# A change to a kernel

A Trainium2 kernel in Tile. Each change is traced through the code before it is run; then its result is given, and at the end why.

## The inputs

From the reference program:

~~~python
D_MODEL = 1024
BATCH = 1
SEQ = 4096
DEPTH = 1
N_META = 16
D_MIX = D_MODEL
HEAD_DIM = 64
D_FOX = D_MIX // 2
D_RWKV = D_MIX - D_FOX
H_FOX = D_FOX // HEAD_DIM
H_RWKV = D_RWKV // HEAD_DIM
RANK_W = 64
RANK_A = 64
Q_BLOCK = 128
NORM_EPS = 1e-6
GN_EPS = 64e-5
NEG_INF = -1e30
FOX_SIZES = (D_FOX, D_FOX, D_FOX, H_FOX, D_FOX)
RWKV_SIZES = (D_RWKV, D_RWKV, D_RWKV, RANK_W, RANK_A, D_RWKV)
D_FOX_IN = sum(FOX_SIZES)
D_RWKV_IN = sum(RWKV_SIZES)
D_IN = D_FOX_IN + D_RWKV_IN
D_SHIFT = 3 * D_RWKV + RANK_W + RANK_A
kernel_name = "hymba_fox_rwkv7_hybrid_block"
_drawn_inputs = setup_inputs
def setup_inputs(seed: int = 0) -> dict:
    key = jax.random.key(seed)
    ks = jax.random.split(key, 20)
    nrm = jax.random.normal
    x = nrm(ks[0], (BATCH, SEQ, D_MODEL), jnp.float32)
    meta = nrm(ks[1], (N_META, D_MODEL), jnp.float32)
    norm_w = 1.0 + 0.1 * nrm(ks[2], (DEPTH, D_MODEL), jnp.float32)
    w_in = nrm(ks[3], (DEPTH, D_MODEL, D_IN), jnp.float32) * D_MODEL ** -0.5
    b_f = jax.random.uniform(ks[4], (DEPTH, H_FOX), jnp.float32, 1.0, 5.0)
    mu_shift = jax.random.uniform(ks[5], (DEPTH, D_SHIFT), jnp.float32)
    w0 = jax.random.uniform(ks[6], (DEPTH, D_RWKV), jnp.float32, -7.0, -1.0)
    w_up = 0.5 * nrm(ks[7], (DEPTH, RANK_W, D_RWKV), jnp.float32) * RANK_W ** -0.5
    a0 = 0.5 * nrm(ks[8], (DEPTH, D_RWKV), jnp.float32)
    a_up = 0.5 * nrm(ks[9], (DEPTH, RANK_A, D_RWKV), jnp.float32) * RANK_A ** -0.5
    k_k = 0.85 + 0.05 * nrm(ks[10], (DEPTH, D_RWKV), jnp.float32)
    k_a = 1.0 + 0.05 * nrm(ks[11], (DEPTH, D_RWKV), jnp.float32)
    r_k = 0.1 * nrm(ks[12], (DEPTH, H_RWKV, HEAD_DIM), jnp.float32)
    gn_w = 1.0 + 0.1 * nrm(ks[13], (DEPTH, D_RWKV), jnp.float32)
    gn_b = 0.02 * nrm(ks[14], (DEPTH, D_RWKV), jnp.float32)
    w_out = nrm(ks[15], (DEPTH, D_MIX, D_MODEL), jnp.float32) * D_MIX ** -0.5
    final_norm_w = 1.0 + 0.1 * nrm(ks[16], (D_MODEL,), jnp.float32)
    return {"x": x, "meta": meta, "norm_w": norm_w, "w_in": w_in, "b_f": b_f,
            "mu_shift": mu_shift, "w0": w0, "w_up": w_up, "a0": a0, "a_up": a_up,
            "k_k": k_k, "k_a": k_a, "r_k": r_k, "gn_w": gn_w, "gn_b": gn_b,
            "w_out": w_out, "final_norm_w": final_norm_w}
def setup_inputs(seed=0):
    import zlib
    import numpy as np
    out = dict(_drawn_inputs(seed))
    spreads = {}
    factors = {'w_up': 7.347, 'gn_b': 7.808}
    for name, (base, spread) in spreads.items():
        noise = np.random.default_rng([zlib.crc32(name.encode()), seed]).standard_normal(out[name].shape)
        drawn = base * np.exp(spread * noise) if base else spread * noise
        out[name] = __import__('jax').numpy.asarray(drawn.astype(out[name].dtype))
    for name, factor in factors.items():
        out[name] = (out[name] * factor).astype(out[name].dtype)
    return out
~~~

## The kernel

This version passes the check below. Parts that the changes do not touch are left out, as marked.

~~~python
import math
from contextlib import ExitStack
import concourse.bass as bass
import concourse.tile as tile
from concourse import mybir
from concourse._compat import with_exitstack
F32 = mybir.dt.float32
F32R = mybir.dt.float32r
F16 = mybir.dt.float16
BF16 = mybir.dt.bfloat16
AF = mybir.ActivationFunctionType
ALU = mybir.AluOpType
PSUM = bass.MemoryType.PSUM
DRAM = bass.MemoryType.DRAM
P = 128
D = 1024
KT = D // P
N_META = 16
HD = 64
NB = 256
C = 32
KAPPA = math.exp(-0.5)
NORM_EPS = 1e-6
GN_EPS = 64e-5
D_FOX = 512
COL_Q, COL_K, COL_V, COL_FL, COL_ZF = 0, 512, 1024, 1536, 1544
COL_R = 2056
COL_ZR = COL_R + 3 * 512 + 128
NRG = 13
U_SCALE = 2.0 ** 10
W_SCALE = 2.0 ** 15
UNSCALE = 1.0 / (U_SCALE * W_SCALE)
QK_SCALE = 2.0 ** 10
PR = (300000, 290000, 295000, 100000, 3000, 97000, 100000, 3000)
NREST = 26
SEG = 1024
CH = 1024
NHL, NSP, NHT = 5, 7, 9
PE_SHARE, PE_LATE = 20, 33
HEADS = (4, 5, 0, 1, 2, 3, 6, 7)
POOL_SHARE = 100
FILL = 1.0
PASS_OF = (2, 2, 1, 3)
QM = 12
PSTEP, WAIT = 4, 4
AHEAD = 4
RATE = 0.265
LEAD = 6
LAG = 6
PARTS = ((0, 0), (0, 1), (1, 0))
P_SHIFT = 15 * math.log(2.0)
class Ordered:
    def __init__(self, tc, eng):
        self.tc, self.eng, self.mode, self.last = tc, eng, None, None
        self.info = mybir.DependencyInfo(mybir.DependencyClass.NoSync, mybir.DependencyReason.DATA)
    def __getattr__(self, name):
        f = getattr(self.eng, name)
        if self.mode is None or name in ("dma_start", "dma_start_transpose"):
            return f
        def call(*args, **kw):
            r = f(*args, **kw)
            if self.mode == "note":
                self.last = r.ins
            elif self.last is not None:
                self.tc.add_manual_dep(r.ins, self.last.name, self.info, reason="order")
            return r
        return call
@with_exitstack
def hymba_kernel(ctx: ExitStack, tc, x, meta, norm_w, w_in, b_f, mu_shift, w0, w_up, a0, a_up,
                 k_k, k_a, r_k, gn_w, gn_b, w_out, final_norm_w, out, stop_after=None):
    nc = tc.nc
    SEQ = x.shape[0]
    T = SEQ + N_META
    NFULL = SEQ // NB
    NT = SEQ // P
    TP = SEQ + P
    G, SP = nc.gpsimd, nc.sync
    V, A, PE = (Ordered(tc, e) for e in (nc.vector, nc.scalar, nc.tensor))
    def order(mode):
        V.mode = A.mode = PE.mode = mode
    def mm(o, l, r, start=True, stop=True):
        PE.matmul(o, lhsT=l, rhs=r, start=start, stop=stop)
    def acc(o, pairs):
        n = o.shape[-1]
        for k, (l, r) in enumerate(pairs):
            mm(o, l, r, k == 0, k == 23)
            if k % QM == QM - 1 and (n == NB or k == 23):
                yield QM * n / NB * (1 if n == NB else 24 / QM) / 48
    def bc(ap, shape):
        return ap.to_broadcast(shape)
    const = ctx.enter_context(tc.tile_pool(name="const", bufs=1, side="left"))
    dram = ctx.enter_context(tc.tile_pool(name="dram", bufs=1, space=DRAM))
    NBLK = NFULL + 1
    u_d = [dram.tile([P, 2, KT, NB], F16, name=f"u_d{b}") for b in range(NBLK)]
    yr_d = dram.tile([4, P, TP], F32, name="yr_d")
    ident = const.tile([P, P], F32, name="ident")
    G.memset(ident, 1.0)
    G.affine_select(out=ident, in_=ident, pattern=[[-1, P]], compare_op=ALU.is_equal, fill=0.0,
                    base=0, channel_multiplier=1)
    tri = const.tile([P, P], F32, name="tri")
    G.memset(tri, 1.0)
    G.affine_select(out=tri, in_=tri, pattern=[[1, P]], compare_op=ALU.is_ge, fill=0.0,
                    base=0, channel_multiplier=-1)
    onesb = const.tile([P, 2], BF16, name="onesb")
    G.memset(onesb, 1.0)
    blk = const.tile([P, P], F32, name="blk")
# ... lines 107 to 109 left out
    epsv = const.tile([P, 2], F32, name="epsv")
    G.memset(epsv[:, 0:1], GN_EPS)
    G.memset(epsv[:, 1:2], P_SHIFT)
    half = const.tile([P, 2], F32, name="half")
# ... lines 114 to 117 left out
    nw = const.tile([P, KT], F32, name="nw")
    SP.dma_start(nw, norm_w[0].rearrange("(k p) -> p k", p=P))
    def prep_weights(pools, ranges, WU, n_out, nb_out=None, width=P, wu=None):
        wpool, (wps, wtag), eng, wb, dq = pools
        off = 0
        pieces = []
# ... lines 124 to 129 left out
        def load(off, cols):
            n = sum(m for (_, m) in cols)
            wst = wpool.tile([P, KT, width], F32, tag=f"wst{width}", name="wst", bufs=wb)
            a = 0
            for (c0, m) in cols:
                dq().dma_start(wst[:, :, a:a + m], w_in[0, :, c0:c0 + m].rearrange("(k p) n -> p k n", p=P))
                a += m
            return wst
        for (off, cols) in pieces:
            wst = load(off, cols)
            for _ in range(WAIT):
                yield 1
            if WU is None:
                WU = wu()
# ... lines 144 to 151 left out
            pss = wps.tile([P, 2], F32, tag=wtag, name="pss")
# ... lines 153 to 156 left out
            ss = wpool.tile([P, 2], F32, tag="ss", name="ss")
            sc = wpool.tile([P, 2], F32, tag="sc", name="sc")
# ... lines 159 to 168 left out
            psb = wps.tile([P, 2, 256], F32, tag=wtag, name="psb")
# ... lines 170 to 179 left out
            A.activation(WU[:, 0, :, off:off + n], wst[:, :, :n], AF.Copy)
            V.tensor_tensor(out=WU[:, 1, :, off:off + n], in0=wst[:, :, :n], in1=WU[:, 0, :, off:off + n],
                            op=ALU.subtract)
            yield 1
    blocks = [(b, b * NB, NB) for b in range(NFULL)] + [(NFULL, SEQ, N_META)]
    def h_rows(t0, n):
        res = []
        if t0 < N_META:
            k = min(n, N_META - t0)
            res.append((0, k, meta[t0:t0 + k, :]))
        a = max(t0, N_META)
        if a < t0 + n:
            res.append((a - t0, t0 + n - a, x[a - N_META:t0 + n - N_META, :]))
        return res
    NJ = NT + 1
    qk_d = [dram.tile([5, P, TP], F16, name=f"qk_d{p}") for p in range(4)]
    v_d = [dram.tile([TP, 2 * P], F16, name=f"v_d{p}") for p in range(4)]
    zf_d = [dram.tile([TP, P], F32, name=f"zf_d{p}") for p in range(4)]
    zr_d = dram.tile([4, P, TP], F32, name="zr_d")
    c_d = dram.tile([8, TP], F32, name="c_d")
    yf_d = dram.tile([SEQ, D_FOX], F32, name="yf_d")
    hp_d = dram.tile([SEQ, D], F32, name="hp_d")
    p_d = dram.tile([NRG, P, TP], F32, name="p_d")
    blk2h = const.tile([P, 2], F32, name="blk2h")
# ... lines 204 to 206 left out
    scs = const.tile([P, 4, 2, 2], F32, name="scs")
    ls = ctx.enter_context(ExitStack())
    wp1 = ls.enter_context(tc.tile_pool(name="wp1", bufs=4, side="left"))
    fi = ls.enter_context(tc.tile_pool(name="fi", bufs=2, side="left"))
    f1 = ls.enter_context(tc.tile_pool(name="f1", bufs=2, side="left"))
    ps_in = ctx.enter_context(tc.tile_pool(name="ps_in", bufs=2, space=PSUM, side="left"))
    with ExitStack() as rs:
        def rpool(name, bufs, **kw):
            return rs.enter_context(tc.tile_pool(name=name, bufs=bufs, side="right", **kw))
# ... lines 216 to 222 left out
        nR = wr.tile([P, 14], F32, name="nR")
        s1 = wr.tile([P, 14], F32, name="s1")
        s2 = wr.tile([P, 14], F32, name="s2")
        wunit = lambda pool: pool.tile([P, 2, KT, 256], F16, tag="w", name="wu")
        with ExitStack() as st0:
            xp = st0.enter_context(tc.tile_pool(name="xp", bufs=2, side="right"))
            wprep = st0.enter_context(tc.tile_pool(name="wprep", bufs=2, side="right"))
            xts = {}
            def load_x(bi):
                b, t0, n = blocks[bi]
                xts[bi] = []
                for s in range(-(-n // P)):
                    m = min(P, n - s * P)
                    xt = xp.tile([P, D], F32, tag="xt", name="xt", bufs=5)
                    if m < P:
                        V.memset(xt, 0.0)
                    for (o, k, src) in h_rows(t0 + s * P, m):
                        (A if bi < 2 else SP).dma_start(xt[o:o + k, :], src)
                    xts[bi].append(xt)
            def make_u(bi):
# ... lines 243 to 245 left out
                u = (fi if bi < 2 else xp).tile([P, 2, KT, NB], F16, tag="u", name="u")
                for s, xt in enumerate(xts.pop(bi)):
                    xs = xp.tile([P, 2, D], F16, tag="xs", name="xs")
                    ss = xp.tile([P, 1], F32, tag="xss", name="xss")
                    rst = xp.tile([P, 1], F32, tag="xrs", name="xrs")
# ... lines 251 to 264 left out
            muT = wr.tile([P, NRG], F32, name="muT")
            SP.dma_start(muT, mu_shift[0].rearrange("(g p) -> p g", p=P))
            wR = []
            def prep_R(j, q=A):
                n = min(256, NRG * P - j * 256)
                wR.append(wunit(wp1 if j < 3 else wp2))
                g = slice(2 * j, 2 * j + n // P)
                c0 = COL_R + 256 * j
                pools = (wprep, (ps_mm, "mm"), V if j == 0 else G, 2, lambda: q)
                ranges, width = ([(c0, P), (c0 + P, P)], P) if j == 0 else ([(c0, n)], 256)
                for _ in prep_weights(pools, ranges, wR[j], nR[:, g], width=width):
                    pass
                V.tensor_scalar(out=nR[:, g], in0=nR[:, g], scalar1=UNSCALE, scalar2=None, op0=ALU.mult)
                V.tensor_tensor(out=s2[:, g], in0=nR[:, g], in1=muT[:, g], op=ALU.mult)
                V.tensor_tensor(out=s1[:, g], in0=nR[:, g], in1=s2[:, g], op=ALU.subtract)
# ... lines 280 to 290 left out
            def pvec(ap, nm):
                t = wr.tile([P, 4], F32, name=nm)
                SP.dma_start(t, ap.rearrange("(g p) -> p g", p=P))
                return t
# ... lines 295 to 301 left out
            ka1 = wr.tile([P, 4], F32, name="ka1")
            ka2 = wr.tile([P, 4], F32, name="ka2")
            G.tensor_scalar(out=ka1, in0=kaT, scalar1=0.5, scalar2=None, op0=ALU.mult)
            G.tensor_scalar(out=ka2, in0=kaT, scalar1=-0.5, scalar2=1.0, op0=ALU.mult, op1=ALU.add)
            wup = wr.tile([65, 512], F32, name="wup")
            SP.dma_start(wup[0:64, :], w_up[0])
            SP.dma_start(wup[64:65, :], w0)
            aup = wr.tile([P, 512], F32, name="aup")
            SP.dma_start(aup[64:128, :], a_up[0])
            mtri = wr.tile([P, P], F32, name="mtri")
# ... lines 312 to 316 left out
            mask = wr.tile([P, 64], F32, name="mask")
# ... lines 318 to 326 left out
            xinit = wr.tile([P, 8, C], BF16, name="xinit")
# ... lines 328 to 332 left out
            WF = wr.tile([P, 2, KT, 8], F16, name="WF")
            nfl = wr.tile([P, 1], F32, name="nfl")
            nflb = wr.tile([P, 8], F32, name="nflb")
            lf = wr.tile([P, NJ, 8], F32, name="lf")
            V.memset(lf, 0.0)
            bfb = wr.tile([P, 8], F32, name="bfb")
# ... lines 339 to 348 left out
        fq = SP
        big = rpool("big", 3)
        tmpp = rpool("tmpp", 1)
        S = tmpp.tile([P, 4, HD], F32, tag="S", name="S0", bufs=3)
        V.memset(S, 0.0)
        def load_u(bi):
            b, t0, n = blocks[bi]
            if n < NB:
                return u_tail
            if u_first:
                return u_first.pop(0)
            u = fi.tile([P, 2, KT, NB], F16, tag="u", name="fu")
            fq.dma_start(u, u_d[b])
            return u
        u_tail = fi.tile([P, 2, KT, C], F16, name="u_tail", bufs=1)
        SP.dma_start(u_tail, u_d[NFULL][:, :, :, :C])
        phases = [[0, 1]] + [[b] for b in range(2, NFULL - 2)] + [[NFULL - 2, NFULL - 1, NFULL]]
        cars = [None] * 7
        width = [NB if n == NB else C for (_, _, n) in blocks]
        def in_proj(bi, u, j):
# ... lines 369 to 371 left out
            ps = ps_in.tile([P, 2, NB], F32, tag="in", name="ps_in")
            prt = fi.tile([P, 2, NB], F32, tag="prt", name="prt")
# ... lines 374 to 383 left out
            if n == NB:
                cars[j] = prj.tile([P, 2], F32, tag=f"car{j}", name="car")
# ... lines 386 to 388 left out
        def qk_weights(p, w, pool):
            n = f1.tile([P, 2], F32, tag="n", name="fn")
            yield from prep_weights(wpools, [(COL_Q + p * P, P), (COL_K + p * P, P)], None, n,
                                    wu=lambda: w.setdefault("wqk", wunit(pool)))
            g = f1.tile([P, 1], F32, tag="g", name="fg")
            V.tensor_tensor(out=g, in0=n[:, 0:1], in1=n[:, 1:2], op=ALU.mult)
            V.tensor_scalar(out=g, in0=g, scalar1=HD ** -0.5, scalar2=None, op0=ALU.mult)
            psg = ps_in.tile([P, 4], F32, tag="in", name="psg")
            mm(psg[:, 0:1], blk, g)
            mm(psg[:, 1:3], bc(g, [P, P]), blk2h)
            gs = f1.tile([P, 4], F32, tag="gs", name="gs")
            V.tensor_scalar(out=gs[:, 0:3], in0=psg[:, 0:3], scalar1=1e-8, scalar2=None, op0=ALU.max)
            sq = fi.tile([P, 1], F32, tag="sqs", name="sqs", bufs=4)
# ... lines 402 to 409 left out
        def vz_weights(p, w, pool):
            n = f1.tile([P, 2], F32, tag="n", name="fn")
            nb = fi.tile([P, 2 * P], F32, tag="nb", name="fnb", bufs=3)
            yield from prep_weights(wpools, [(COL_V + p * P, P), (COL_ZF + p * P, P)], None, n, nb,
                                    wu=lambda: w.setdefault("wvz", wunit(pool)))
            V.tensor_scalar(out=nb[:, 0:P], in0=nb[:, 0:P], scalar1=0.5 / QK_SCALE, scalar2=None, op0=ALU.mult)
            V.tensor_scalar(out=nb[:, P:], in0=nb[:, P:], scalar1=UNSCALE, scalar2=None, op0=ALU.mult)
            w.update(nb=nb)
        def qk_block(p, w, bi, u):
            b, t0, n = blocks[bi]
            wqk = w["wqk"]
            ps = ps_in.tile([P, 2, NB], F32, tag="in", name="ps_qk")
            qk = fi.tile([P, 5, NB], F16, tag="qk", name="qk")
# ... lines 423 to 432 left out
        def vz_block(p, w, bi, u):
# ... lines 434 to 437 left out
            ps = ps_in.tile([P, 2, 2 * P], F32, tag="in", name="ps_vz")
# ... lines 439 to 441 left out
            vt = fi.tile([P, 2, 2, 2, HD], F16, tag="vt", name="vt")
# ... lines 443 to 459 left out
        def fl_block(bi, u):
            b, t0, n = blocks[bi]
            ns = -(-n // P)
            m = min(n, P)
            psf = ps_in.tile([P, 2, 8], F32, tag="in", name="psf")
            for s in range(ns):
                yield from acc(psf[:m, s], [(u[:, h, kt, s * P:s * P + m], WF[:, ww, kt])
                                            for kt in range(KT) for (h, ww) in PARTS])
            V.tensor_tensor(out=lf[:m, 2 * b:2 * b + ns], in0=psf[:m, :ns],
                            in1=bc(nflb[:m].unsqueeze(1), [m, ns, 8]), op=ALU.mult)
        def t1k():
            return fi.tile([P, 256], F32, tag="t1k", name="t1k", bufs=2)
        zn = fi.tile([P, 4], F32, name="zn", bufs=1)
        def gate_weights(j, w, pool):
            yield from prep_weights(wpools, [(COL_ZR + 256 * j, P), (COL_ZR + 256 * j + P, P)], None,
                                    zn[:, 2 * j:2 * j + 2], wu=lambda: w.setdefault("wz", wunit(pool)))
            V.tensor_scalar(out=zn[:, 2 * j:2 * j + 2], in0=zn[:, 2 * j:2 * j + 2], scalar1=0.5 * UNSCALE,
                            scalar2=None, op0=ALU.mult)
        def gate_block(w, j, bi, u):
            b, t0, n = blocks[bi]
            ps = ps_in.tile([P, 2, NB], F32, tag="in", name="ps_zr")
            zt = fi.tile([P, 2, NB], F32, tag="prt", name="zt2")
            th = fi.tile([P, 2, NB], F32, tag="prt", name="th2")
# ... lines 483 to 488 left out
            V.scalar_tensor_tensor(out=zt[:, :, :n], in0=th[:, :, :n], scalar=1.0, in1=zt[:, :, :n],
                                   op0=ALU.add, op1=ALU.mult)
            fq.dma_start(zr_d[2 * j:2 * j + 2, :, t0:t0 + n].rearrange("g p t -> p g t"), zt[:, :, :n])
        def forget():
            N = NJ * 8
            t2 = fi.tile([P, 5 * NB // 2], F32, tag="qk", name="fgt")
            e, s = (t2[:, i * N:(i + 1) * N] for i in range(2))
            s2_ = fi.tile([P, 2 * NB], F32, tag="prt", name="fgs")[:, :N]
            xx = lf.rearrange("p j h -> p (j h)")
            V.tensor_tensor(out=lf, in0=lf, in1=bc(bfb.unsqueeze(1), [P, NJ, 8]), op=ALU.add)
            V.scalar_tensor_tensor(out=e, in0=xx, scalar=-1.0, in1=xx, op0=ALU.mult, op1=ALU.max)
            A.activation(e, e, AF.Exp, scale=-1.0)
            acc = e
            V.tensor_scalar(out=s, in0=e, scalar1=2.0, scalar2=None, op0=ALU.add)
            V.reciprocal(s, s)
            V.tensor_tensor(out=s, in0=s, in1=e, op=ALU.mult)
            V.tensor_tensor(out=s2_, in0=s, in1=s, op=ALU.mult)
            V.tensor_scalar(out=acc, in0=s2_, scalar1=2.0 / 15, scalar2=2.0 / 13, op0=ALU.mult, op1=ALU.add)
            for dd in (11, 9, 7, 5, 3, 1):
                V.tensor_tensor(out=acc, in0=acc, in1=s2_, op=ALU.mult)
                V.tensor_scalar(out=acc, in0=acc, scalar1=2.0 / dd, scalar2=None, op0=ALU.add)
            V.tensor_tensor(out=acc, in0=acc, in1=s, op=ALU.mult)
            V.scalar_tensor_tensor(out=xx, in0=xx, scalar=0.0, in1=acc,
                                   op0=ALU.min, op1=ALU.subtract)
            last = f1.tile([8, 2], F32, tag="rowl", name="rowl")
            V.memset(last, 0.0)
            for j0 in range(0, NJ, 2):
                k = min(2, NJ - j0)
                psc = ps_in.tile([8, 2, P], F32, tag="in", name="fpsc")
                for j in range(k):
                    mm(psc[:, j], lf[:, j0 + j], tri)
                row = t1k()[:8]
                for j in range(k):
                    V.tensor_scalar(out=row[:, j * P:(j + 1) * P], in0=psc[:, j],
                                    scalar1=last[:, 0:1] if j == 0 else row[:, j * P - 1:j * P],
                                    scalar2=None, op0=ALU.add)
                last = f1.tile([8, 2], F32, tag="rowl", name="rowl")
                V.tensor_copy(last[:, 0:1], row[:, k * P - 1:k * P])
                SP.dma_start(c_d[:, j0 * P:(j0 + k) * P], row[:, :k * P])
                yield 1
        wd = [{} for _ in range(6)]
# ... lines 530 to 536 left out
        prep = [((1, 0), (-1, 0), qk_weights(2, wd[2], wp1)), ((1, 1), (0, 0), vz_weights(2, wd[2], wp1)),
                ((2, 0), (0, 1), qk_weights(0, wd[0], wp1)), ((2, 1), (0, 2), vz_weights(0, wd[0], wp1)),
                ((2, 2), (1, 0), qk_weights(1, wd[1], wp1)), ((2, 3), (1, 1), vz_weights(1, wd[1], wp1)),
                ((3, 0), (2, 0), qk_weights(3, wd[3], wp1)), ((3, 1), (2, 1), vz_weights(3, wd[3], wp1)),
                ((3, 2), (2, 2), gate_weights(0, wd[4], wp1)), ((3, 3), (2, 3), gate_weights(1, wd[5], wp1))]
        prep = [[*x, 0] for x in prep]
        ended = (-1, 0)
        done = [0] * 4
        def step():
            while prep and (prep[0][1] <= ended or prep[0][3] < WAIT):
                if next(prep[0][2], None) is not None:
                    prep[0][3] += 1
                    return True
                prep.pop(0)
            return False
        beside_ = []
        def run_pass(i):
            nonlocal ended, fq
            if i >= 2:
                fq = G
            for ip, ph in enumerate(phases):
                us = [load_u(bi) for bi in ph]
                for j, f in enumerate(passes[i]):
                    while prep and prep[0][0] <= (i, j):
                        if step():
                            yield 0.05
                    for bi, u in zip(ph, us):
                        yield from f(bi, u)
                        if beside_ and next(beside_[0], None) is None:
                            beside_.pop()
                        if i > 0 or ip >= 4:
                            for _ in range(PSTEP):
                                step()
                    if ip == len(phases) - 1:
                        ended = (i, j)
                done[i] += len(ph)
            if i == 0:
                beside_.append(forget())
        def projections():
            for i in range(4):
                yield from run_pass(i)
# ... lines 578 to 581 left out
        def rwkv_pre(st):
# ... lines 583 to 590 left out
            tw = tmpp.tile([65, P], F32, tag="tw", name="tw")
            V.memset(tw[64:65, :], 1.0)
            A.activation(tw[0:64, :ns], pr[0:64, 12, sl], AF.Tanh)
            psw = ps_mm.tile([P, 512], F32, tag="mm", name="psw")
            mm(psw[:ns], tw[:, :ns], wup)
            yield
            thw = tmpp.tile([P, 512], F32, tag="t1", name="thw")
            A.activation(thw[:ns], psw[:ns], AF.Tanh, scale=0.5)
            V.tensor_scalar(out=thw[:ns], in0=thw[:ns], scalar1=1.0, scalar2=None, op0=ALU.add)
            psc = ps_mm.tile([P, 4, P], F32, tag="mm", name="psc")
# ... lines 601 to 603 left out
            Pt = tmpp.tile([P, 4, 4, C + 1], F32, tag="Pt", name="Pt")
# ... lines 605 to 607 left out
            PC = big.tile([P, 4, nch], F32, tag="PC", name="PC")
            V.tensor_copy(PC, Pt[:, :, :, C])
            iP = tmpp.tile([P, 4, ns], F32, tag="iP", name="iP")
            A.activation(iP, psc[:, :, :ns], AF.Exp, scale=-1.0)
            psa = ps_mm.tile([P, 4, P], F32, tag="mm", name="psa")
# ... lines 613 to 615 left out
            tha = tmpp.tile([P, 4, ns], F32, tag="tha", name="tha")
            for g in range(4):
                A.activation(tha[:, g], psa[:, g, :ns], AF.Tanh, scale=0.5, bias=a0T[:, g:g + 1])
            kk0 = tmpp.tile([P, 4, ns], F32, tag="kk0", name="kk0")
            V.tensor_tensor(out=kk0, in0=Kk, in1=B4(kkT), op=ALU.mult)
            t1 = tmpp.tile([P, 4, ns], F32, tag="t1", name="t1")
            A.activation(t1, kk0, AF.Square)
            pss = ps_mm.tile([P, 8], F32, tag="mm", name="psk")
# ... lines 624 to 626 left out
            rn2 = tmpp.tile([P, 8], F32, tag="rn2", name="rn2")
            V.tensor_scalar(out=rn2[:ns], in0=pss[:ns], scalar1=2.0, scalar2=2e-12, op0=ALU.mult, op1=ALU.add)
            V.reciprocal(rn2[:ns], rn2[:ns])
            psr = ps_mm.tile([P, 4, P], F32, tag="mm", name="psr")
# ... lines 631 to 637 left out
            AR = big.tile([P, 4, 4, 2, C], F32, tag="AR", name="AR")[:, :, :nch]
            BK = tmpp.tile([P, 4, 4, 2, C], F32, tag="BK", name="BK")[:, :, :nch]
# ... lines 640 to 652 left out
            SC = big.tile([P, 4, 4, 2 * C], F32, tag="SC", name="SC")
            AB = tmpp.tile([P, 4, 4, C], F32, tag="t1", name="AB")
            for c0 in range(0, nch, 2):
                w = min(2, nch - c0)
                psx = ps_sx.tile([P, 2, 4, 64], F32, tag="sx", name="psx")
# ... lines 658 to 673 left out
            a_d = dram.tile([nh, C, C], F32, name="a_d", tag="a_d", bufs=3)
            x_d = dram.tile([nh, C, C], F32, name="x_d", tag="x_d", bufs=3)
# ... lines 676 to 678 left out
            Am = tmpp.tile([P, C * C], F32, tag="Am", name="Am")
# ... lines 680 to 683 left out
            X = tmpp.tile([P, 8, C], F32, tag="X", name="X", bufs=2)
            tm = tmpp.tile([P, 8, C], F32, tag="tm", name="tm")
# ... lines 686 to 693 left out
            XT = big.tile([P, 4, 4, C], F32, tag="XT", name="XT")
# ... lines 695 to 699 left out
        def rwkv_pre2(st):
# ... lines 701 to 704 left out
            psv = ps_mm.tile([P, 4, P], F32, tag="mm", name="psv")
            for g in range(4):
                PE.transpose(psv[:ns, g], Vv[:, g], ident)
            VT = tmpp.tile([P, 2, 4, HD], F32, tag="iP", name="VT")
            A.activation(VT[:ns].rearrange("p a g d -> p g a d"),
                         psv[:ns].rearrange("p g (a d) -> p g a d", d=HD), AF.Copy)
            UV = big.tile([P, 4, 4, HD], F32, tag="UV", name="UV", bufs=2)
            v_dr = dram.tile([P, 2, 4 * HD], F32, name="v_dr", tag="v_dr", bufs=3)
# ... lines 713 to 722 left out
            BT = big.tile([P, 4, 4, HD], F32, tag="BT", name="BT", bufs=2)
            for c0 in range(0, nch, 2):
                w = min(2, nch - c0)
                pst = ps_sx.tile([P, 4, 2, HD], F32, tag="sx", name="pst")
# ... lines 727 to 736 left out
            psbo = ps_mm.tile([P, 4, P], F32, tag="mm", name="psbo")
            mm(psbo[:, :, :ns], blk, tha)
            bon = big.tile([P, 4, ns], F32, tag="bon", name="bon", bufs=3)
# ... lines 740 to 742 left out
        def rwkv_chain(st):
            nonlocal S
            XT, BT, UV, PC, SC, AR = (st[k] for k in ("XT", "BT", "UV", "PC", "SC", "AR"))
            st["Y"] = Y = tmpp.tile([P, 4, 2, HD], F32, tag="Y", name="Y", bufs=2)
            for c in range(st["nch"]):
                spc = tmpp.tile([P, 4, HD], F32, tag="spc", name="spc")
                V.tensor_tensor(out=spc, in0=S, in1=bc(PC[:, :, c:c + 1], [P, 4, HD]), op=ALU.mult)
                psz = ps_chz.tile([P, 2, 4, HD], F32, tag="chz", name="psz")
# ... lines 751 to 759 left out
                Z = tmpp.tile([P, 4, HD], F32, tag="Z", name="Z", bufs=2)
# ... lines 761 to 763 left out
                psu = ps_ch.tile([P, 4, HD], F32, tag="ch", name="psu")
# ... lines 765 to 771 left out
                pso = ps_ch.tile([P, 4, HD], F32, tag="ch", name="pso")
# ... lines 773 to 776 left out
                Sn = tmpp.tile([P, 4, HD], F32, tag="S", name="S", bufs=3)
                V.tensor_tensor(out=Sn, in0=pso, in1=spc, op=ALU.add)
                S = Sn
# ... lines 780 to 788 left out
        def rwkv_post(st):
# ... lines 790 to 793 left out
            mu = tmpp.tile([P, 8], F32, tag="gmu", name="gmu")
            va = tmpp.tile([P, 8], F32, tag="gva", name="gva")
# ... lines 796 to 799 left out
            sq = tmpp.tile([P, 8, HD], F32, tag="kk0", name="sqd")
# ... lines 801 to 806 left out
            psd = ps_mm.tile([P, 4, P], F32, tag="mm", name="psd")
# ... lines 808 to 810 left out
            Yt = tmpp.tile([P, 4, ns], F32, tag="kk0", name="Yt")
# ... lines 812 to 819 left out
        def load_p(k):
            if k < len(subs):
                while done[0] <= k * P // NB:
                    next(fill)
                t0, ns = subs[k]
                pr = prj.tile([P, NRG, P], F32, tag="pr", name="pr")
                SP.dma_start(pr[:, :, :ns], p_d[:, :, t0:t0 + ns].rearrange("g p t -> p g t"))
                sts[k] = dict(pr=pr, ns=ns, t0=t0)
        def beside(k):
            load_p(k + 3)
            if k + 2 < len(subs):
                yield from rwkv_pre(sts[k + 2])
            if k > 0:
                yield from rwkv_post(sts.pop(k - 1))
            if k + 2 < len(subs):
                yield from rwkv_pre2(sts[k + 2])
# ... lines 836 to 862 left out
        for _ in rwkv_post(sts.pop(len(subs) - 1)):
            pass
    if stop_after == "R":
        with tc.tile_pool(name="dbg", bufs=2) as dbg:
            for g in range(4):
                for i in range(0, T, 512):
                    w = min(512, T - i)
                    t = dbg.tile([P, 512], F32, name="dbgt")
# ... lines 871 to 873 left out
    with ExitStack() as fs:
        def apool(name, bufs, **kw):
            return fs.enter_context(tc.tile_pool(name=name, bufs=bufs, side="right", **kw))
        DQ = A
        NCH = SEQ // CH
# ... lines 879 to 883 left out
        identb = fw.tile([P, P], BF16, name="identb")
        V.tensor_copy(identb, ident)
        dmask = fw.tile([P, P], BF16, name="dmask")
        G.memset(dmask, 0.0)
        G.affine_select(out=dmask, in_=dmask, pattern=[[-1, P]], compare_op=ALU.is_ge, fill=-1e30,
                        base=0, channel_multiplier=1)
        def projected(p, t):
            nonlocal spent
            while done[PASS_OF[p]] * NB < min(t, SEQ + 1):
                spent += next(late)
        def head_load(h, c):
            p, hp = divmod(h, 2)
            q0 = 64 * hp
            ta = c * CH
            n = CH if c < NCH - 1 else T - ta
            projected(p, ta + n)
            Kt = kv.tile([P, CH + N_META], F16, tag="K", name="K")
            for a in range(2):
                DQ.dma_start(Kt[64 * a:64 * a + 64, :n], qk_d[p][3 + a, q0:q0 + 64, ta:ta + n])
            cb = kv.tile([P, CH + N_META], F32, tag="cb", name="cb")
            DQ.dma_start(cb[:, :n], bc(c_d[h:h + 1, ta:ta + n], [P, n]))
            unscaled[h, c] = cb, n
            Vt = kv.tile([P, CH // P + 1, P], F16, tag="V", name="Vt")
            DQ.dma_start(Vt[:, :CH // P], v_d[p][ta:ta + CH, hp * P:hp * P + P].rearrange("(j t) e -> t j e", t=P))
            if n > CH:
                DQ.dma_start(Vt[:N_META, CH // P], v_d[p][SEQ:T, hp * P:hp * P + P])
            return Kt, Vt, cb
        unscaled = {}
        def scale_sums(h, c):
            if (h, c) in unscaled:
                p, hp = divmod(h, 2)
                cb, n = unscaled.pop((h, c))
                V.tensor_scalar(out=cb[:, :n], in0=cb[:, :n], scalar1=scs[:, p, 1, hp:hp + 1], scalar2=None,
                                op0=ALU.mult)
        def chunk(x):
            c = min(x // CH, NCH - 1)
            return c, x - c * CH
        nseg, npe, spent = 0, 0, 0
        steps = [(hx, i) for hx in range(8) for i in range(NT)]
        rows = {}
        width_of = lambda i: N_META + P * (i + 1)
# ... lines 925 to 927 left out
        need = lambda i: chunk(width_of(i) - 1)[0]
        def fetch(x, i):
            for (xx, ii) in ((x, i), (x, min(i + (5 if i > 8 else 3), NT - 1)), (min(x + (i + 6) // NT, 7), (i + 6) % NT)):
                for c in range(need(ii) + 1):
                    if c not in heads[HEADS[xx]]:
                        heads[HEADS[xx]][c] = head_load(HEADS[xx], c)
        def load_q(n):
            if n >= len(steps) or n in qz:
                return
            hx, i = steps[n]
            h = HEADS[hx]
            p, hp = divmod(h, 2)
            q0 = 64 * hp
            t0 = N_META + i * P
            projected(p, t0 + 4 * P)
            Q = at.tile([P, 2, 4 * P], F16, tag="Q", name="Q")
            for a in range(2):
                DQ.dma_start(Q[64 * a:64 * a + 64], qk_d[p][a:a + 2, q0:q0 + 64, t0:t0 + 4 * P].rearrange("v p t -> p v t"))
            Zt = at.tile([P, 4, HD], F32, tag="Z", name="Zt", bufs=3)
            DQ.dma_start(Zt, zf_d[p][t0:t0 + 4 * P, q0:q0 + 64].rearrange("(s t) e -> t s e", t=P))
            qz[n] = Q, Zt
        def scores(n, sg):
# ... lines 950 to 953 left out
            if sg == 0:
                fetch(hx, i)
                x2, i2 = steps[min(n + 1, len(steps) - 1)]
                for (x_, i_) in ((hx, i), (x2, i2)):
                    for c in range(need(i_) + 1):
                        scale_sums(HEADS[x_], c)
# ... lines 960 to 963 left out
                mt = at.tile([P, 8], F32, tag="mt", name="mt", bufs=4)
# ... lines 965 to 967 left out
            W = width_of(i)
            qs = slice((i % 4) * P, (i % 4) * P + P)
            a, b = sg * SEG, min(sg * SEG + SEG, W)
            sp = at.tile([P, SEG], F32, tag="sp", name="sp", bufs=NSP)
# ... lines 972 to 974 left out
            ps = ps_q.tile([P, SEG], F32, tag="q", name="ps_q")
# ... lines 976 to 986 left out
            if b == W:
                r["nm"] = nm = at.tile([P, 8], F32, tag="nm", name="nm", bufs=12)
                V.tensor_scalar(out=nm[:, 0:1], in0=mt[:, sg:sg + 1], scalar1=-1.0, scalar2=P_SHIFT,
                                op0=ALU.mult, op1=ALU.add)
        def weights(n, sg):
            nonlocal nseg, npe
            r = rows[n]
            W = width_of(steps[n][1])
            nn = min(SEG, W - sg * SEG)
            nt = -(-nn // P)
            sp, nm = r["sps"][sg], r["nm"]
            A.activation(sp[:, :nn], sp[:, :nn], AF.Exp, bias=nm[:, 0:1], accum_out=nm[:, 1 + sg:2 + sg])
            ht = at.tile([P, 2 * SEG // P, P], F16, tag="ht", name="ht", bufs=NHT)[:, :2 * nt]
            r["hts"].append(ht)
            if nn == SEG:
                npe += PE_SHARE if steps[n][0] < 5 else PE_LATE
                if npe >= 100:
                    npe -= 100
                    later.append((sp, ht, nt))
                    return
            hl = at.tile([P, 2 * SEG], F16, tag="hl", name="hl", bufs=NHL)[:, :2 * nt * P]
            hl3 = hl.rearrange("p (a k) -> p a k", a=2)
            if nn % P:
                G.memset(hl3[:, :, nn:], 0.0)
            A.activation(hl3[:, 0, :nn], sp[:, :nn], AF.Copy)
            eng = V
            if nn > P:
                nseg += 1
                eng = G if nseg * POOL_SHARE % 100 < POOL_SHARE else V
            eng.tensor_tensor(out=hl3[:, 1, :nn], in0=sp[:, :nn], in1=hl3[:, 0, :nn], op=ALU.subtract)
            SP.dma_start_transpose(out=ht, in_=hl)
        later = []
        def transposes():
            sp, ht, nt = later.pop(0)
            pt = ps_q.tile([P, nt, P], F32, tag="q", name="ps_w")
            PE.mode = "behind"
            for j in range(nt):
                PE.transpose(pt[:, j], sp[:, j * P:(j + 1) * P], ident)
                PE.mode = None
            A.activation(ht[:, :nt], pt, AF.Copy)
            V.tensor_tensor(out=ht[:, nt:], in0=pt, in1=ht[:, :nt], op=ALU.subtract)
        def output(n, sg):
# ... lines 1029 to 1031 left out
            W = width_of(i)
            nn = min(SEG, W - sg * SEG)
            nt = -(-nn // P)
            if sg == 0:
                r["pso"] = ps_o.tile([P, P], F32, tag="o", name="ps_o")
# ... lines 1037 to 1053 left out
            o1 = at.tile([P, HD], F32, tag="o1", name="o1", bufs=2)
            A.activation(o1, pso[:, HD:], AF.Copy)
            V.tensor_tensor(out=o1, in0=pso[:, 0:HD], in1=o1, op=ALU.add)
            if i % 4 == 0:
                yos[n] = at.tile([P, 4, HD], F32, tag="yo", name="yo")
# ... lines 1059 to 1067 left out
        def out_weights(ow, op, k0, res):
            res += [ow.tile([P, 4, D], F32R, name="OH"), ow.tile([P, 4, D], F32R, name="OL")]
            wts = {}
            for k in range(5):
                if k < 4:
                    wts[k] = op.tile([P, D], F32, tag="xt", name="wt")
                    DQ.dma_start(wts[k], w_out[0, (k0 + k) * P:(k0 + k + 1) * P, :])
                if k > 0:
                    wt = wts.pop(k - 1)
                    A.activation(res[0][:, k - 1], wt, AF.Copy)
                    V.tensor_tensor(out=res[1][:, k - 1], in0=wt, in1=res[0][:, k - 1].bitcast(F32), op=ALU.subtract)
                yield 0.2
        def split(op, y):
            yH = op.tile([P, 4, P], F32R, tag="yH", name="yH")
            yL = op.tile([P, 4, P], F32R, tag="yL", name="yL")
            A.activation(yH, y, AF.Copy)
            V.tensor_tensor(out=yL, in0=y, in1=yH.bitcast(F32), op=ALU.subtract)
            return yH, yL
        def out_proj(OW, ys, xt):
            yH, yL = ys
            for c in range(2):
                psp = ps_in.tile([P, 512], F32, tag="in", name="ps_p")
                cs = slice(c * 512, (c + 1) * 512)
                k = 0
                for kt in range(4):
                    for (yy, ww) in ((yH, 0), (yH, 1), (yL, 0)):
                        mm(psp, yy[:, kt], OW[ww][:, kt, cs], k == 0, k == 11)
                        k += 1
                V.tensor_tensor(out=xt[:, cs], in0=psp, in1=xt[:, cs], op=ALU.add)
        def rwkv_out(op, OW):
            for i in range(NT):
                t0 = N_META + i * P
                yr = op.tile([P, 4, P], F32, tag="yr", name="yr")
                zr = op.tile([P, 4, P], F32, tag="zr", name="zr")
                DQ.dma_start(yr, yr_d[:, :, t0:t0 + P].rearrange("g p t -> p g t"))
                DQ.dma_start(zr, zr_d[:, :, t0:t0 + P].rearrange("g p t -> p g t"))
                xt = op.tile([P, D], F32, tag="xt", name="oxt")
# ... lines 1105 to 1109 left out
        def filler():
            yield from fill
            ls.close()
            with ExitStack() as os_:
                ow = os_.enter_context(tc.tile_pool(name="ow", bufs=1, side="left"))
                op = os_.enter_context(tc.tile_pool(name="op", bufs=2, side="left"))
                OW = []
                yield from out_weights(ow, op, 4, OW)
                for _ in rwkv_out(op, OW):
                    yield 1.0
# ... lines 1120 to 1158 left out
        for _ in late:
            pass
        ow = fs.enter_context(tc.tile_pool(name="owf", bufs=1, side="left"))
        op = fs.enter_context(tc.tile_pool(name="opf", bufs=2, side="left"))
        OW = []
        loads = out_weights(ow, op, 0, OW)
        fnw = op.tile([P, D], F32, name="fnw", bufs=1)
        DQ.dma_start(fnw, bc(final_norm_w.unsqueeze(0), [P, D]))
        def out_prep(i):
            yf = op.tile([P, D_FOX], F32, tag="yf", name="yf")
            DQ.dma_start(yf, yf_d[i * P:(i + 1) * P])
            xt = op.tile([P, D], F32, tag="xt", name="oxt")
            DQ.dma_start(xt, hp_d[i * P:(i + 1) * P])
            pst = ps_in.tile([P, 4, P], F32, tag="in", name="ps_t")
            for g in range(4):
                PE.transpose(pst[:, g], yf[:, g * P:(g + 1) * P], ident)
            return split(op, pst), xt
        def out_rows(i, ys, xt):
            out_proj(OW, ys, xt)
            ss = op.tile([P, 2], F32, tag="ss", name="oss")
            sq = op.tile([P, D], BF16, tag="sq", name="osq", bufs=1)
            A.activation(sq, xt, AF.Square, scale=2.0 ** -5, accum_out=ss[:, 0:1])
            V.tensor_scalar(out=ss[:, 0:1], in0=ss[:, 0:1], scalar1=NORM_EPS, scalar2=None, op0=ALU.add)
            G.tensor_tensor(out=ss[:, 1:2], in0=ss[:, 0:1], in1=half[:, 0:1], op=ALU.pow)
            V.scalar_tensor_tensor(out=xt, in0=xt, scalar=ss[:, 1:2], in1=fnw, op0=ALU.mult, op1=ALU.mult)
            DQ.dma_start(out[i * P:(i + 1) * P], xt)
        ready, row = None, 0
        def output_rows(n):
            nonlocal ready, row
            while row < n:
                nxt = out_prep(row)
                if ready is not None:
                    out_rows(row - 1, *ready)
                ready = nxt
                row += 1
# ... lines 1194 to 1201 left out
_INS = ['x', 'meta', 'norm_w', 'w_in', 'b_f', 'mu_shift', 'w0', 'w_up', 'a0', 'a_up', 'k_k', 'k_a', 'r_k',
        'gn_w', 'gn_b', 'w_out', 'final_norm_w']
def kernel(**inputs):
# ... lines 1205 to 1211 left out
    for name in _INS:
# ... lines 1213 to 1216 left out
        args.append(nc.dram_tensor(f"in_{name}_dram", a.shape, _mybir.dt.from_np(a.dtype), kind="ExternalInput").ap())
    shape = arrays["in_x_dram"].shape
    args.append(nc.dram_tensor("out_0_dram", shape, _mybir.dt.from_np(_np.dtype("float32")), kind="ExternalOutput").ap())
# ... lines 1220 to 1224 left out
~~~

## The check

Each version is built for the chip and then run in the instruction-level simulator with its race detector on. The run must end, and the outputs must be finite and agree with the reference within bounds. A version can fail by a data race, a semaphore race, a deadlock, NaN or inf, wrong values, a read of memory that it has not written, or a refusal by the build. The simulator fills memory that was never written with NaN and refuses most reads of bytes that still belong to an earlier tile. Tile gives a tile its slot at its first write; tiles of one tag take their slots in the order in which the code first writes them, while other ready work may be reordered; a deadlock over slots is found when the kernel is built.

## Change 1, to the kernel above

~~~diff
--- before.py
+++ after.py
@@ -38,11 +38,9 @@
 NHL, NSP, NHT = 5, 7, 9
 PE_SHARE, PE_LATE = 20, 33
 HEADS = (4, 5, 0, 1, 2, 3, 6, 7)
-POOL_SHARE = 100
 FILL = 1.0
 PASS_OF = (2, 2, 1, 3)
 QM = 12
-PSTEP, WAIT = 4, 4
 AHEAD = 4
 RATE = 0.265
 LEAD = 6
@@ -135,10 +133,9 @@
                 dq().dma_start(wst[:, :, a:a + m], w_in[0, :, c0:c0 + m].rearrange("(k p) n -> p k n", p=P))
                 a += m
             return wst
-        for (off, cols) in pieces:
-            wst = load(off, cols)
-            for _ in range(WAIT):
-                yield 1
+        wst = load(*pieces[0])
+        yield 2
+        for ip, (off, cols) in enumerate(pieces):
             if WU is None:
                 WU = wu()
             n = sum(m for (_, m) in cols)
@@ -180,7 +177,9 @@
             A.activation(WU[:, 0, :, off:off + n], wst[:, :, :n], AF.Copy)
             V.tensor_tensor(out=WU[:, 1, :, off:off + n], in0=wst[:, :, :n], in1=WU[:, 0, :, off:off + n],
                             op=ALU.subtract)
-            yield 1
+            if ip + 1 < len(pieces):
+                wst = load(*pieces[ip + 1])
+            yield 2
     blocks = [(b, b * NB, NB) for b in range(NFULL)] + [(NFULL, SEQ, N_META)]
     def h_rows(t0, n):
         res = []
@@ -197,6 +196,7 @@
     zf_d = [dram.tile([TP, P], F32, name=f"zf_d{p}") for p in range(4)]
     zr_d = dram.tile([4, P, TP], F32, name="zr_d")
     c_d = dram.tile([8, TP], F32, name="c_d")
+    cs_d = [dram.tile([2, TP], F32, name=f"cs_d{p}") for p in range(4)]
     yf_d = dram.tile([SEQ, D_FOX], F32, name="yf_d")
     hp_d = dram.tile([SEQ, D], F32, name="hp_d")
     p_d = dram.tile([NRG, P, TP], F32, name="p_d")
@@ -490,26 +490,29 @@
                                    op0=ALU.add, op1=ALU.mult)
             fq.dma_start(zr_d[2 * j:2 * j + 2, :, t0:t0 + n].rearrange("g p t -> p g t"), zt[:, :, :n])
         def forget():
-            N = NJ * 8
-            t2 = fi.tile([P, 5 * NB // 2], F32, tag="qk", name="fgt")
-            e, s = (t2[:, i * N:(i + 1) * N] for i in range(2))
-            s2_ = fi.tile([P, 2 * NB], F32, tag="prt", name="fgs")[:, :N]
-            xx = lf.rearrange("p j h -> p (j h)")
-            V.tensor_tensor(out=lf, in0=lf, in1=bc(bfb.unsqueeze(1), [P, NJ, 8]), op=ALU.add)
-            V.scalar_tensor_tensor(out=e, in0=xx, scalar=-1.0, in1=xx, op0=ALU.mult, op1=ALU.max)
-            A.activation(e, e, AF.Exp, scale=-1.0)
-            acc = e
-            V.tensor_scalar(out=s, in0=e, scalar1=2.0, scalar2=None, op0=ALU.add)
-            V.reciprocal(s, s)
-            V.tensor_tensor(out=s, in0=s, in1=e, op=ALU.mult)
-            V.tensor_tensor(out=s2_, in0=s, in1=s, op=ALU.mult)
-            V.tensor_scalar(out=acc, in0=s2_, scalar1=2.0 / 15, scalar2=2.0 / 13, op0=ALU.mult, op1=ALU.add)
-            for dd in (11, 9, 7, 5, 3, 1):
-                V.tensor_tensor(out=acc, in0=acc, in1=s2_, op=ALU.mult)
-                V.tensor_scalar(out=acc, in0=acc, scalar1=2.0 / dd, scalar2=None, op0=ALU.add)
-            V.tensor_tensor(out=acc, in0=acc, in1=s, op=ALU.mult)
-            V.scalar_tensor_tensor(out=xx, in0=xx, scalar=0.0, in1=acc,
-                                   op0=ALU.min, op1=ALU.subtract)
+            for ja in range(0, NJ, 9):
+                nj = min(9, NJ - ja)
+                N = nj * 8
+                t3 = t1k()
+                e, s, s2_ = (t3[:, i * N:(i + 1) * N] for i in range(3))
+                xl = lf[:, ja:ja + nj]
+                xx = xl.rearrange("p j h -> p (j h)")
+                V.tensor_tensor(out=xl, in0=xl, in1=bc(bfb.unsqueeze(1), [P, nj, 8]), op=ALU.add)
+                V.scalar_tensor_tensor(out=e, in0=xx, scalar=-1.0, in1=xx, op0=ALU.mult, op1=ALU.max)
+                A.activation(e, e, AF.Exp, scale=-1.0)
+                acc = e
+                V.tensor_scalar(out=s, in0=e, scalar1=2.0, scalar2=None, op0=ALU.add)
+                V.reciprocal(s, s)
+                V.tensor_tensor(out=s, in0=s, in1=e, op=ALU.mult)
+                V.tensor_tensor(out=s2_, in0=s, in1=s, op=ALU.mult)
+                V.tensor_scalar(out=acc, in0=s2_, scalar1=2.0 / 15, scalar2=2.0 / 13, op0=ALU.mult, op1=ALU.add)
+                for dd in (11, 9, 7, 5, 3, 1):
+                    V.tensor_tensor(out=acc, in0=acc, in1=s2_, op=ALU.mult)
+                    V.tensor_scalar(out=acc, in0=acc, scalar1=2.0 / dd, scalar2=None, op0=ALU.add)
+                V.tensor_tensor(out=acc, in0=acc, in1=s, op=ALU.mult)
+                V.scalar_tensor_tensor(out=xx, in0=xx, scalar=0.0, in1=acc,
+                                       op0=ALU.min, op1=ALU.subtract)
+                yield 1
             last = f1.tile([8, 2], F32, tag="rowl", name="rowl")
             V.memset(last, 0.0)
             for j0 in range(0, NJ, 2):
@@ -526,6 +529,11 @@
                 V.tensor_copy(last[:, 0:1], row[:, k * P - 1:k * P])
                 SP.dma_start(c_d[:, j0 * P:(j0 + k) * P], row[:, :k * P])
                 yield 1
+        def scaled_sums(p):
+            ct = fi.tile([P, 5 * NB // 2], F32, tag="qk", name="ct")[:, :2 * NJ].rearrange("p (h j) -> p h j", h=2)
+            fq.dma_start(ct, c_d[2 * p:2 * p + 2].rearrange("h (q j) -> q h j", q=P))
+            G.tensor_tensor(out=ct, in0=ct, in1=bc(scs[:, p, 1].unsqueeze(2), [P, 2, NJ]), op=ALU.mult)
+            fq.dma_start(cs_d[p].rearrange("h (q j) -> q h j", q=P), ct)
         wd = [{} for _ in range(6)]
         unit = lambda f, *a: lambda bi, u: f(*a, bi, u)
         pair_units = lambda p: [unit(qk_block, p, wd[p]), unit(vz_block, p, wd[p])]
@@ -543,12 +551,13 @@
         ended = (-1, 0)
         done = [0] * 4
         def step():
-            while prep and (prep[0][1] <= ended or prep[0][3] < WAIT):
-                if next(prep[0][2], None) is not None:
+            while prep and (prep[0][1] <= ended or prep[0][3] < 1):
+                what = next(prep[0][2], None)
+                if what is not None:
                     prep[0][3] += 1
-                    return True
+                    return what
                 prep.pop(0)
-            return False
+            return 0
         beside_ = []
         def run_pass(i):
             nonlocal ended, fq
@@ -559,17 +568,21 @@
                 for j, f in enumerate(passes[i]):
                     while prep and prep[0][0] <= (i, j):
                         if step():
-                            yield 0.05
+                            yield 0.3 if i >= 2 else 0.05
                     for bi, u in zip(ph, us):
                         yield from f(bi, u)
                         if beside_ and next(beside_[0], None) is None:
                             beside_.pop()
                         if i > 0 or ip >= 4:
-                            for _ in range(PSTEP):
+                            if step() == 1 and i >= 2:
                                 step()
                     if ip == len(phases) - 1:
                         ended = (i, j)
                 done[i] += len(ph)
+                if i > 0 and ip == (len(phases) - 2 if i == 1 else 1):
+                    for p in range(4):
+                        if PASS_OF[p] == i:
+                            scaled_sums(p)
             if i == 0:
                 beside_.append(forget())
         def projections():
@@ -901,24 +914,16 @@
             for a in range(2):
                 DQ.dma_start(Kt[64 * a:64 * a + 64, :n], qk_d[p][3 + a, q0:q0 + 64, ta:ta + n])
             cb = kv.tile([P, CH + N_META], F32, tag="cb", name="cb")
-            DQ.dma_start(cb[:, :n], bc(c_d[h:h + 1, ta:ta + n], [P, n]))
-            unscaled[h, c] = cb, n
+            DQ.dma_start(cb[:, :n], bc(cs_d[p][hp:hp + 1, ta:ta + n], [P, n]))
             Vt = kv.tile([P, CH // P + 1, P], F16, tag="V", name="Vt")
             DQ.dma_start(Vt[:, :CH // P], v_d[p][ta:ta + CH, hp * P:hp * P + P].rearrange("(j t) e -> t j e", t=P))
             if n > CH:
                 DQ.dma_start(Vt[:N_META, CH // P], v_d[p][SEQ:T, hp * P:hp * P + P])
             return Kt, Vt, cb
-        unscaled = {}
-        def scale_sums(h, c):
-            if (h, c) in unscaled:
-                p, hp = divmod(h, 2)
-                cb, n = unscaled.pop((h, c))
-                V.tensor_scalar(out=cb[:, :n], in0=cb[:, :n], scalar1=scs[:, p, 1, hp:hp + 1], scalar2=None,
-                                op0=ALU.mult)
         def chunk(x):
             c = min(x // CH, NCH - 1)
             return c, x - c * CH
-        nseg, npe, spent = 0, 0, 0
+        npe, nhl, spent = 0, 0, 0
         steps = [(hx, i) for hx in range(8) for i in range(NT)]
         rows = {}
         width_of = lambda i: N_META + P * (i + 1)
@@ -927,7 +932,7 @@
         heads = {h: {} for h in range(8)}
         need = lambda i: chunk(width_of(i) - 1)[0]
         def fetch(x, i):
-            for (xx, ii) in ((x, i), (x, min(i + (5 if i > 8 else 3), NT - 1)), (min(x + (i + 6) // NT, 7), (i + 6) % NT)):
+            for (xx, ii) in ((x, i), (x, min(i + (5 if i > 8 else 4), NT - 1)), (min(x + (i + 6) // NT, 7), (i + 6) % NT)):
                 for c in range(need(ii) + 1):
                     if c not in heads[HEADS[xx]]:
                         heads[HEADS[xx]][c] = head_load(HEADS[xx], c)
@@ -953,10 +958,6 @@
             head = heads[h]
             if sg == 0:
                 fetch(hx, i)
-                x2, i2 = steps[min(n + 1, len(steps) - 1)]
-                for (x_, i_) in ((hx, i), (x2, i2)):
-                    for c in range(need(i_) + 1):
-                        scale_sums(HEADS[x_], c)
                 load_q(n - n % 4)
                 if n % 4 == 2:
                     load_q(n + 2)
@@ -989,7 +990,7 @@
                 V.tensor_scalar(out=nm[:, 0:1], in0=mt[:, sg:sg + 1], scalar1=-1.0, scalar2=P_SHIFT,
                                 op0=ALU.mult, op1=ALU.add)
         def weights(n, sg):
-            nonlocal nseg, npe
+            nonlocal npe, nhl
             r = rows[n]
             W = width_of(steps[n][1])
             nn = min(SEG, W - sg * SEG)
@@ -1006,14 +1007,11 @@
                     return
             hl = at.tile([P, 2 * SEG], F16, tag="hl", name="hl", bufs=NHL)[:, :2 * nt * P]
             hl3 = hl.rearrange("p (a k) -> p a k", a=2)
-            if nn % P:
+            if nhl < NHL:
+                nhl += 1
                 G.memset(hl3[:, :, nn:], 0.0)
             A.activation(hl3[:, 0, :nn], sp[:, :nn], AF.Copy)
-            eng = V
-            if nn > P:
-                nseg += 1
-                eng = G if nseg * POOL_SHARE % 100 < POOL_SHARE else V
-            eng.tensor_tensor(out=hl3[:, 1, :nn], in0=sp[:, :nn], in1=hl3[:, 0, :nn], op=ALU.subtract)
+            G.tensor_tensor(out=hl3[:, 1, :nn], in0=sp[:, :nn], in1=hl3[:, 0, :nn], op=ALU.subtract)
             SP.dma_start_transpose(out=ht, in_=hl)
         later = []
         def transposes():
~~~

### Trace

**Step 1. The hunks in order.**
- H1: removes `POOL_SHARE`, `PSTEP`, `WAIT`.
- H2: `prep_weights` loads piece 0 first, yields 2, and loads piece ip+1 after the last read of piece ip; tag `wst{width}`, `bufs=wb`.
- H3: new DRAM tiles `cs_d[p]`, [2, TP].
- H4: `forget` runs the log-sigmoid in groups of 9 blocks in `t1k()` tiles; one yield per group.
- H5: new `scaled_sums(p)`: tile `ct` on tag `qk`, reads `c_d` and `scs`, writes `cs_d[p]`.
- H6: `step` prefetch threshold is 1 and it returns the yielded value.
- H7: `run_pass` makes one step per block, changes yield weights, calls `scaled_sums`.
- H8: `head_load` reads `cs_d`; `scale_sums` and `unscaled` go.
- H9: counters renamed; `fetch` looks 4 ahead instead of 3; the call of `scale_sums` goes.
- H10: `weights` memsets the `hl` tail only while `nhl < NHL`; the subtract always runs on G.

**Step 2. Sizes.** SEQ = 4096, TP = 4224, NT = 32, NJ = 33, NFULL = 16. `phases` = [0,1], then [2] to [13], then [14,15,16]: 14 phases, 17 blocks.

**Step 3. H2 and H6, weight slots.** Is `wst` replaced while still read? The last printed reads are `A.activation(WU[:, 0, ...], wst[:, :, :n], AF.Copy)` and the subtract; `wst = load(*pieces[ip + 1])` comes after both, so the old tile has no later reader. Before `prep[0][1] <= ended`, `prep[0][3] < 1` lets exactly one `next` through, which ends at `yield 2`, ahead of `WU = wu()`. A `wp1` slot is therefore still not written before the gate opens. The line `while prep and prep[0][0] <= (i, j)` forces completion before use. The middle of `prep_weights` is left out; removed names may not survive there, which cannot be tested. All printed yields are 2, so `step() == 1` depends on unseen yields and affects pacing only.

**Step 4. H4, scratch.** Groups: ja = 0, 9, 18, 27 with nj = 9, 9, 9, 6. N = 72, so e = 0:72, s = 72:144, s2_ = 144:216, inside 256 columns; the last N = 48 ends at 144. Each slice is written before its read: e by `scalar_tensor_tensor`, s by `tensor_scalar(out=s, in0=e...)`, s2_ by `s*s`. Blocks 0 to 32 of `lf` are each handled once. Each `t3` is finished before its yield, so tag `t1k` (2 bufs) holds nothing across yields.

**Step 5. H7, is `c_d` complete at the first `scaled_sums`?** `forget` yields 4 times, then 17 times (j0 = 0, 2, ..., 32): 21 yields. It advances once per (unit, block) of pass 1. For i = 1 the call comes at ip = 12, after blocks 0 to 13, that is 14 blocks. The `prep` list has deadlines (1,0) and (1,1), matching `pair_units` with two units: 28 advances, at least the 21 needed. `passes` itself is left out. On two units all 17 DMAs into `c_d` are traced first: j0 = 32 writes columns 4096:4224, closing the range at TP. With PASS_OF = (2,2,1,3), p = 2 is scaled in pass 1, p = 0, 1 in pass 2 at ip = 1, p = 3 in pass 3 at ip = 1.

**Step 6. H5, operands.** `ct` = 66 fp32 per partition, viewed [128, 2, 33]; `c_d` rows of 4224 = 128 × 33, and store and load use the same `"h (q j) -> q h j"`. G multiplies SBUF operands only; the Trainium skill, "GPSIMD Engine Reference", bars only PSUM for it. The tile size 640 fp32 = 2560 bytes equals the `qk` slot [5, 256] F16. `scs[:, p, 1]` is written in the unseen part of `qk_weights`; its deadlines (1,0), (2,0), (2,2), (3,0) all pass in ip = 0, before the call. The old code read the same values per partition on all 128 partitions, so the product is unchanged.

**Step 7. H8, is `cs_d` written before `head_load` reads it?** `projected(p, ta + n)` needs `done * 256 >= min(t, 4097)`. For c = 0, t = 1024, done must be 4. In passes 2 and 3 the call comes at ip = 1 with done = 3, with no yield between, so it precedes. In pass 1 the call comes at done = 14, while `projected` would be content at done = 4. Heads 4, 5 (p = 2) come first; whether pass 1 has ended before attention starts lies in omitted lines. This stays open as a possible fault only.

**Step 8. H9.** Looking 4 ahead loads chunk 1 at i = 3 (need(7): width 1040, c = 1). The `kv` bufs are unseen; a slot deadlock cannot be tested.

**Step 9. H10, who writes the `hl` tail?** `SP.dma_start_transpose(out=ht, in_=hl)` reads all `2 * nt * P` columns. The writers are `A.activation(hl3[:, 0, :nn]...)`, `G.tensor_tensor(out=hl3[:, 1, :nn]...)` and the memset of `[:, :, nn:]`. W = 16 + 128(i+1), so the last segment always has nn % 128 = 16.
- i = 0: nn = 144, nt = 2, tail 144:256, nhl 0→1, memset.
- i = 1 to 4: nn = 272, 400, 528, 656; memset each, nhl reaches 5. Rows up to i = 6 have W ≤ 912, one segment, no PE path.
- i = 5: nn = 784, nt = 7, `hl` = 1792 columns, halves of 896. `nhl < NHL` is false. Columns 784:896 and 1680:1792 are not written under this tile.

This sixth tile reuses a slot of the 5. If it takes the i = 0 slot, that tile covered columns 0:512 only, so those bytes were never written by any `hl` tile; in any other slot they belong to an earlier tile or are unwritten (i = 4 covered 0:1536, and 784:896 held its low-half data, not zeros). The transpose reads them regardless. The simulator refuses most reads of bytes still belonging to an earlier tile; these addresses also served the released RWKV pools on the right side. The removed `if nn % P` was the only writer for every later row. The order in which `pipeline` calls `weights` is unseen, but any sixth tile with a partial segment fails alike.

**Step 10. H10, the subtract.** For nn = 16 it moves from V to G: fp32 and F16 SBUF operands, Tile orders it after the copy on A that writes `hl3[:, 0]`. An empty memset slice cannot arise, since the five guarded calls all have nn % 128 = 16.

**Step 11. Weighing.** No printed line gives a build refusal; the slot changes of steps 3 and 8 are untested. Step 7 is possible and would also be a read of unwritten memory. Step 9 is certain on every schedule: at row i = 5 of head 4 the DMA transpose reads tail columns that its tile never wrote. The forecast is a refused read of unwritten or stale bytes, with NaN the lesser alternative.

Verdict before the run: it reads memory that it has not written, or goes out of bounds (chance of passing: 3 in 100).

### Result

The version read memory that it had not written, or went out of bounds.

~~~text
RuntimeError: Attempt to read data for sbuf tensor hl_26645 (id: 1993) accessed memory that's potentially conflicting with
  - BT_24074 (line 736, id: 1777)
  - BT_24730 (line 736, id: 1828)
~~~

## Trying a fix

Step 9 found this fault: `hl_26645` is the `hl` tile whose tail the transpose reads without a write, and `BT_24074` and `BT_24730` (line 736) are earlier RWKV tiles on those bytes. Every `hl` tile needs its own tail memset, so the `nhl` guard has to go.

~~~diff
--- before.py
+++ after.py
@@ -924,5 +924,5 @@
             c = min(x // CH, NCH - 1)
             return c, x - c * CH
-        npe, nhl, spent = 0, 0, 0
+        npe, spent = 0, 0
         steps = [(hx, i) for hx in range(8) for i in range(NT)]
         rows = {}
@@ -991,5 +991,5 @@
                                 op0=ALU.mult, op1=ALU.add)
         def weights(n, sg):
-            nonlocal npe, nhl
+            nonlocal npe
             r = rows[n]
             W = width_of(steps[n][1])
@@ -1008,6 +1008,5 @@
             hl = at.tile([P, 2 * SEG], F16, tag="hl", name="hl", bufs=NHL)[:, :2 * nt * P]
             hl3 = hl.rearrange("p (a k) -> p a k", a=2)
-            if nhl < NHL:
-                nhl += 1
+            if nn % P:
                 G.memset(hl3[:, :, nn:], 0.0)
             A.activation(hl3[:, 0, :nn], sp[:, :nn], AF.Copy)
~~~

With `if nn % P`, columns nn to 128 * nt of both halves are written in each tile with a partial block, and full blocks have no tail, so the transpose reads only written columns. No tile or slot is added. The remaining risk is step 7's open point, `cs_d[2]` read before `scaled_sums(2)`. The failing run had already reached an `hl` read, which follows the first head's loads, so that risk weighs little. Chance of passing: 88 in 100.

The patched version passed the check.

The run confirms that a memset in each partial tile cures the fault; it was not run on a chip. It gives up the once-per-slot saving: every partial tile gets a Pool memset again. "Every `hl` tile needs its own tail memset" is too wide: a tile with nn = 1024 has no tail. That step 7's `cs_d` doubt weighed little was inferred from an order resting on left-out lines; the pass bears out the ordering in the simulator only.

## Why change 1 failed

The deciding rule is the checker's, as its message shows: most reads of bytes that still belong to an earlier tile are refused. Before the change `if nn % P` protected this transpose.

Once-per-slot zeroing also fails by the code alone, since the tail moves with nt. Whether a chip's output would suffer depends on whether the left-out lines of `output` contract over those rows; not run.

The trace in hindsight. Step 9 decided it. One sentence of step 8 is false: looking 4 ahead does not bring chunk 1 to i = 3. The third entry of `fetch`, `(i + 6) % NT`, already asks for need(7) at i = 1 in both versions, so changing 3 to 4 alters no load. Two phrases of step 1 are also wrong. The counters are not renamed: `nseg` is dropped, and `nhl` is a new counter of memsets. H7 does not always make one step per block: from pass 2 on, `if step() == 1 and i >= 2` allows a second.

The patched version keeps the `wst` reordering, the `cs_d` ordering and the 4-ahead fetch, so the doubts of steps 3 and 8 are settled by the build, and that of step 7 for the simulator only. Step 5 inferred two units for pass 1 without seeing `passes`; step 6 rested on the unseen write of `scs`; step 9's list of rows assumed row order for `weights`, which the message does not confirm. The words "on every schedule" in step 11 therefore hold for a sixth `hl` tile with a partial segment, and for row i = 5 of head 4 in particular only if `weights` is called in row order.

To carry over. When a per-tile memset of padding becomes a once-per-slot memset, check that each later tile of the tag writes every byte its reader takes, and whether the padding's offset moves with the tile's shape.
